# A change to a kernel

A Trainium2 kernel in raw Bass for eight cores. Each change is traced through the code before it is run; then its result is given, and at the end why.

## The inputs

From the reference program:

~~~python
D_MODEL = 2048
BATCH = 8
SEQ = 2048
DEPTH = 1
D_ATT = D_MODEL // 2
ATT_HEAD_DIM = 128
N_ATT_HEADS = D_ATT // ATT_HEAD_DIM
Q_BLOCK = 128
D_SSD = D_MODEL
SSD_HEAD_DIM = 64
N_SSD_HEADS = D_SSD // SSD_HEAD_DIM
SSD_GROUPS = 8
D_STATE = 128
CONV_K = 4
CHUNK = 128
D_XBC = D_SSD + 2 * SSD_GROUPS * D_STATE
D_MIX = D_ATT + D_SSD
PROJ_SIZES = (D_ATT, D_ATT, D_ATT, N_ATT_HEADS, D_ATT, D_SSD, D_XBC, N_SSD_HEADS)
D_PROJ = sum(PROJ_SIZES)
NORM_EPS = 1e-5
kernel_name = "fox_ssd_parallel_heads_deepnorm"
def setup_inputs(seed: int = 0) -> dict:
    key = jax.random.key(seed)
    ks = jax.random.split(key, 12)
    beta = (8.0 * DEPTH) ** -0.25
    x = jax.random.normal(ks[0], (BATCH, SEQ, D_MODEL), jnp.float32)
    w_in = jax.random.normal(ks[1], (DEPTH, D_MODEL, D_PROJ), jnp.float32) * D_MODEL ** -0.5
    b_forget = 2.0 + 0.5 * jax.random.normal(ks[2], (DEPTH, N_ATT_HEADS), jnp.float32)
    conv_w = jax.random.normal(ks[3], (DEPTH, CONV_K, D_XBC), jnp.float32) * CONV_K ** -0.5
    conv_b = 0.02 * jax.random.normal(ks[4], (DEPTH, D_XBC), jnp.float32)
    dt0 = jnp.exp(jax.random.uniform(ks[5], (DEPTH, N_SSD_HEADS), jnp.float32,
                                     math.log(1e-3), math.log(1e-1)))
    dt_bias = dt0 + jnp.log(-jnp.expm1(-dt0))
    a_log = jnp.log(jax.random.uniform(ks[6], (DEPTH, N_SSD_HEADS), jnp.float32, 1.0, 16.0))
    d_skip = 1.0 + 0.1 * jax.random.normal(ks[7], (DEPTH, N_SSD_HEADS), jnp.float32)
    ssd_norm_w = 1.0 + 0.1 * jax.random.normal(ks[8], (DEPTH, D_SSD), jnp.float32)
    w_out = jax.random.normal(ks[9], (DEPTH, D_MIX, D_MODEL), jnp.float32) * (D_MIX ** -0.5) * beta
    ln_g = 1.0 + 0.1 * jax.random.normal(ks[10], (DEPTH, D_MODEL), jnp.float32)
    ln_b = 0.02 * jax.random.normal(ks[11], (DEPTH, D_MODEL), jnp.float32)
    return {"x": x, "w_in": w_in, "b_forget": b_forget, "conv_w": conv_w, "conv_b": conv_b,
            "dt_bias": dt_bias, "a_log": a_log, "d_skip": d_skip, "ssd_norm_w": ssd_norm_w,
            "w_out": w_out, "ln_g": ln_g, "ln_b": ln_b}
~~~

## The kernel

This version passes the check below. Parts that the changes do not touch are left out, as marked.

~~~python
import math
import numpy as np
import concourse.bass as bass
import concourse.mybir as mybir
from concourse.bass_utils import run_bass_kernel_spmd
F32 = mybir.dt.float32
BF16 = mybir.dt.bfloat16
AF = mybir.ActivationFunctionType
ALU = mybir.AluOpType
L = 2048
D = 2048
NCORES = 8
SCALE = 1.0 / math.sqrt(128.0)
ALPHA = 2.0 ** 0.25
EPS = 1e-5
Q0, K0, V0, F0, ZA0, ZS0, XBC0, DT0 = 0, 1024, 2048, 3072, 3080, 4104, 6152, 10248
FM = ("xs0", "xs1", "B", "C", "k", "q")
def fm_cols(kind, i):
    return {"xs0": XBC0 + i * 256, "xs1": XBC0 + i * 256 + 128, "B": XBC0 + 2048 + i * 128,
            "C": XBC0 + 3072 + i * 128, "k": K0 + i * 128, "q": Q0 + i * 128}[kind]
def wpack_plan():
    offs = {}
    o = 0
    offs["fdt"] = o
    o += 16 * 64
    for i in range(8):
        for kind in FM:
            offs[(kind, i)] = o
            o += 2048
        for j in range(4):
            offs[("tok%d" % j, i)] = o
            o += 2048
    return offs, o
def make_wpack(w_in):
    offs, tot = wpack_plan()
    wp = np.zeros((128, tot), np.float32)
    w3 = w_in.reshape(16, 128, w_in.shape[1])
    blk = np.zeros((16, 128, 64), np.float32)
    blk[:, :, 0:8] = w3[:, :, F0:F0 + 8]
    blk[:, :, 32:64] = w3[:, :, DT0:DT0 + 32]
    wp[:, 0:1024] = blk.transpose(1, 0, 2).reshape(128, 1024)
    for i in range(8):
        for kind in FM:
            c = fm_cols(kind, i)
            o = offs[(kind, i)]
            wp[:, o:o + 2048] = w3[:, :, c:c + 128].transpose(1, 0, 2).reshape(128, 2048)
        t = np.concatenate([w3[:, :, V0 + i * 128:V0 + (i + 1) * 128], w3[:, :, ZA0 + i * 128:ZA0 + (i + 1) * 128],
                            w3[:, :, ZS0 + i * 256:ZS0 + (i + 1) * 256]], axis=2)
        for j in range(4):
            o = offs[("tok%d" % j, i)]
            wp[:, o:o + 2048] = t[4 * j:4 * j + 4].transpose(1, 0, 2).reshape(128, 2048)
    return wp
CP_FIELDS = [("prm", 8), ("dskip", 32), ("convw", 128), ("convb", 32), ("ident", 128), ("e127", 128),
             ("rst", 512), ("normw", 2048), ("lng", 2048), ("lnb", 2048)]
def cp_layout():
    offs = {}
    o = 0
    for n, w in CP_FIELDS:
        offs[n] = (o, w)
        o += w
    return offs, o
def make_cpack(b_forget, conv_w, conv_b, dt_bias, a_log, d_skip, ssd_norm_w, ln_g, ln_b):
    offs, tot = cp_layout()
    cp = np.zeros((128, tot), np.float32)
    def put(name, arr):
        o, w = offs[name]
        cp[:, o:o + w] = arr
    put("ident", np.eye(128, dtype=np.float32))
    e = np.zeros((128, 128), np.float32)
    e[127, :] = 1.0
    put("e127", e)
    rst = np.ones((128, 512), np.float32)
    rst[32:64, 0::128] = 0.0
    put("rst", rst)
    prm = np.zeros((128, 8), np.float32)
    prm[0:8, 0] = b_forget
    prm[32:64, 0] = dt_bias
    prm[:, 1] = 1.0
    prm[0:32, 1] = -1.0
    prm[32:64, 2] = a_log
    prm[:, 3] = -0.5
    prm[:, 4] = EPS
    put("prm", prm)
    put("dskip", np.tile(d_skip[None, :], (128, 1)))
    put("convw", conv_w.T.reshape(32, 128, 4).transpose(1, 0, 2).reshape(128, 128))
    put("convb", conv_b.reshape(32, 128).T)
    put("normw", np.tile(ssd_norm_w[None, :], (128, 1)))
    put("lng", np.tile(ln_g[None, :], (128, 1)))
    put("lnb", np.tile(ln_b[None, :], (128, 1)))
    return cp
NSLOT = 10
PROJ = (0, 1, 2)
SB, PV0, PV1, YB, CBK = 3, 4, 5, 6, 7
KORD = ("k", "xs0", "q", "xs1", "B", "C", "tok0", "tok1", "tok2", "tok3")
CONVS = ("xs0", "xs1", "B", "C")
OFF0 = (0, 0, 4, 12)
LAST = 31
def on_pe(s):
    return s < 4 or s == LAST
def unit_order():
    first = [("fdt", 0), ("k", 0), ("xs0", 0), ("q", 0), ("xs1", 0), ("tab", 0), ("k", 1), ("xs0", 1), ("q", 1),
             ("fdt", 1), ("xs1", 1), ("B", 0), ("B", 1), ("C", 0), ("tab", 1), ("C", 1)]
    first += [("tok%d" % tt, q) for q in (0, 1) for tt in range(4)]
    rest = []
    for s in range(2, 32):
        kinds = ["k", "xs0", "q", "xs1", "tok0", "B", "tok1", "C", "tok2", "tok3"]
        if s < 4:
            kinds = ["fdt"] + kinds[:4] + ["tab"] + kinds[4:]
        elif s % 4 == 0:
            kinds = ["k", "xs0", "q", "xs1", "B", "C", "tok0", "tok1", "tok2", "tok3"]
        rest += [(kind, s) for kind in kinds]
    return first + rest
UNITS = unit_order()
PLACE, UCOUNT, VORD, FORD, XORD = {}, {}, {}, {}, {}
def count_units():
    place = units = 0
    for u in UNITS:
        PLACE[u] = place
        place += 2 if u[0] == "tab" else 1
        if u[0] in ("xs0", "xs1", "B") and on_pe(u[1]):
            XORD[u] = len(XORD)
        if u[0] != "tab":
            units += 1
            UCOUNT[u] = units
        if u[0] in CONVS:
            VORD[u] = len(VORD)
        if u[0] in ("xs0", "xs1"):
            FORD[u] = len(FORD)
    for t in range(16):
        for n in range(4):
            PLACE[("out", t, n)] = place
            place += 1
count_units()
KEPT = {u: sum(w[1] % 4 < 3 for w in VORD if VORD[w] <= VORD[u]) for u in VORD}
def kept_before(v):
    return sum(w[1] % 4 < 3 for w in VORD if VORD[w] < v)
def nk(s):
    return 4 * (s % 4) + 4
ABASE = [sum(nk(x) for x in range(s)) for s in range(33)]
PRO_ACT = [(q, n) for q in range(4) for n in ("x", "e", "l", "cd", "de", "ea", "ln", "et") if q or n != "et"]
PRO_DVE = [(q, n) for q in range(4) for n in ("ab", "sp", "lg", "cy", "cs", "tk", "G", "gr", "df", "dt", "mx", "nb", "bo", "eb")
           if not (n == "cy" and q == 0) and not (n == "gr" and q == 3) and not (n in ("bo", "eb") and q == 0)]
PA = {k: n + 1 for n, k in enumerate(PRO_ACT)}
PD = {k: n + 1 for n, k in enumerate(PRO_DVE)}
def chunk(n):
    s = n // 4
    return s, s // 4, n % 16, n % 4
def states(n):
    return n + 1 - (n + 1) // 16
def offs(n):
    return n + 1 - (n // 16 + 1)
def slot_table():
    queue = list(range(10)) + [0, 1, 2, 3, 4, 5, 6, 10, 11, 12, 7, 8, 9]
    while len(queue) < 83:
        queue.append(queue[-13])
    before, held = {}, {}
    for n, k in enumerate(queue):
        before[n] = held.get(k)
        held[k] = n
    nth = [sum(q == queue[n] for q in queue[:n + 1]) for n in range(83)]
    return queue, before, nth
QUEUE, BEFORE, NTH = slot_table()
def tr_bank(x):
    return YB if x % 2 == 0 else CBK
def tr_ahead(n, bank):
    s = n // 4
    if n % 4 or s == 1 or not on_pe(s):
        return []
    steps = (0, 1) if s == 0 else (s,)
    return [u for u in XORD if u[1] in steps and tr_bank(XORD[u]) == bank]
def block_done(n):
    i, kind = n // 10, KORD[n % 10]
    return UCOUNT[("tok3" if kind[:3] == "tok" else kind, 4 * i + 3)]
def free_bank(place_of):
    kind = place_of[0]
    if kind == "out":
        return (("res", 4 * place_of[1] + place_of[2] + 1),)
    s = place_of[1]
    if kind == "fdt":
        return (("pro_act", PA[(s, "x")]),)
    if kind == "k":
        return (("kT", s + 1),)
    if kind == "q":
        return (("qT", s + 1),)
    if kind in CONVS:
        return (("acc", VORD[place_of] + 1),)
    t = 4 * s + int(kind[3:]) + 1
    return (("tz", t), ("gz", t))
FREE = {}
def count_banks():
    for u, place in PLACE.items():
        if u[0] == "tab":
            FREE[place] = (("pro_dve", PD[(u[1], "tk")]),)
            FREE[place + 1] = (("pro_act", PA[(u[1], "cd")]), ("pro_dve", PD[(u[1], "df")]))
        else:
            FREE[place] = free_bank(u)
count_banks()
UNIT = 3.46
STEP = 41.0
TILE = 20.8
GROUPS0 = [(0, 4), (4, 8), (8, 12), (12, 14)] + [(j, j + 1) for j in range(14, 24)]
GROUPS = [(4 * j, 4 * j + 4) for j in range(6)]
STREAM = [(0, 1), "k", (0, 2), (0, 3), "xs0", "q", "xs1", (1, 0), (1, 1), (1, 2), (1, 3), "B", "C",
          "tok0", "tok1", "tok2", "tok3", (2, 0), (2, 1), (2, 2), (2, 3)]
def mm(n):
    return n * 0.000421 + 0.0015
def act(n, scalars=0, total=False):
    return 0.19 + 0.095 * scalars + n * 0.000833 + (0.19 if total else 0.0)
def dve(n, scalars=0, mode=1):
    return (n / mode + 148) / 960.0 + 0.05 * scalars
def pool(n, two=True):
    return (0.6 if n == 1 else 0.2 if two else 0.35) + n * (0.0021 if two else 0.0011)
class Agenda:
    NOTICE = {"pe": 1.12, "act": 0.17, "dve": 0.17, "pool": 0.17, "sp": 0.22}
    def __init__(self):
        self.pieces = {}
    def add(self, eng, rank, length, piece, after=(), move=None):
        assert piece not in self.pieces, piece
        self.pieces[piece] = (eng, rank, length, [p for p in after if p is not None], move)
    def order(self):
        index = {p: n for n, p in enumerate(self.pieces)}
        left, then = {}, {p: [] for p in self.pieces}
        for p, (eng, rank, length, after, move) in self.pieces.items():
            left[p] = len(after)
            for x in after:
                then[x].append(p)
        ready = {p: 0.0 for p in self.pieces}
        open_ = {e: [] for e in self.NOTICE}
        free = {e: 0.0 for e in self.NOTICE}
        wire = {"pool": 0.0, "sp": 0.0}
        lists = {e: [] for e in self.NOTICE}
        for p in self.pieces:
            if not left[p]:
                open_[self.pieces[p][0]].append(p)
        while any(open_.values()):
            best = None
            for e, waiting in open_.items():
                if waiting:
                    t = max(free[e], min(ready[p] for p in waiting))
                    if best is None or t < best[0]:
                        best = (t, e)
            t, e = best
            can = [p for p in open_[e] if ready[p] <= t]
            p = min(can, key=lambda x: (self.pieces[x][1], index[x]))
            open_[e].remove(p)
            eng, rank, length, after, move = self.pieces[p]
            free[e] = end = t + length
            if move is not None:
                size, rate, late = move
                begin = max(end, wire[e])
                us = size / (rate * 1000.0)
                if e == "sp" and wire["pool"] > begin:
                    us += min(3.0 * us + 3.0, wire["pool"] - begin)
                wire[e] = begin + us
                end = begin + us + 1.6 + late
            elif e == "pe":
                end += 0.2 if p[0] not in ("unit", "out") or p[-1] in (3, 24) else 0.0
            else:
                end += 0.1 if e == "act" else 0.06
            lists[e].append(p)
            for x in then[p]:
                other = self.pieces[x][0]
                ready[x] = max(ready[x], end + (0.0 if e == other == "pe" else self.NOTICE[other]))
                left[x] -= 1
                if not left[x]:
                    open_[other].append(x)
        assert sum(len(v) for v in lists.values()) == len(self.pieces), "pieces come before themselves"
        return lists
def bank_readers(u):
    kind, s = u[0], u[-1]
    if kind == "tab":
        return [[("tab1", s)], [("cd", s), ("tab2", s)]]
    if kind == "fdt":
        return [[("px", s)]]
    if kind in ("k", "q"):
        return [[(kind, s)]]
    if kind in CONVS:
        return [[("conva", kind, s)]]
    if kind == "out":
        return [[("res", u[1], u[2])]]
    return [[("tokZ", kind, s), ("tokD", kind, s)]]
READERS = {}
for unit_, place_ in PLACE.items():
    for n_, pieces_ in enumerate(bank_readers(unit_)):
        READERS[place_ + n_] = pieces_
def plan():
    g = Agenda()
    add = g.add
    begun, rank_of = {}, {}
    t = 0.0
    for u in UNITS:
        rank_of[u] = t
        if u[0] != "tab":
            t += UNIT
        if u[0] == "tok3":
            if u[1] >= 2:
                t += 4.5
            begun[u[1] + 1] = t
    base = t
    begun[1] = begun[2]
    begun[0] = begun[2] - 4 * UNIT
    def x_piece(q, j):
        if (q, j) == (0, 0):
            return [("start", "act"), ("start", "dve")]
        return [("x3", j)] if q == 3 else [("first", STREAM.index((q, j)))]
    def block_piece(n):
        return ("first", STREAM.index(KORD[n])) if n < 10 else ("slab", n)
    def last_unit(n):
        k = KORD[n % 10]
        return ("unit", "tok3" if k[:3] == "tok" else k, 4 * (n // 10) + 3, 3)
    def tok_ready(kinds, s):
        return [("trc" if on_pe(s) else "tr", kind, s) for kind in kinds]
    def tables(q):
        return [("tab4", q)] + ([("et", q)] if q else [("ln", q)])
    def row_ready(s):
        return ("row", s % 4) if s < 8 else ("copy", s % 4)
    def att_end(s):
        return [("pv", s, nk(s) - 1)] if s >= 0 else []
# ... lines 319 to 344 left out
        prior = None
# ... lines 346 to 513 left out
        before = [last_unit(BEFORE[n])] if BEFORE[n] is not None else tables(3) + [("row", 3)]
        if i > 1 and k < 3:
            before.append(("tokD", ("tok3", "tok0", "tok3")[k], (4 * i - 3, 4 * i - 2, 4 * i - 2)[k]))
        add("pool", rank, 1.0, ("slab", n), before, (1 << 20, 300.0 if i > 1 else 230.0, 0.0))
    for n in range(10):
        add("pool", begun[14 + n] + 8, 1.0, ("wob", n), [("st_att", 9 + n)] + ([("wob", n - 2)] if n >= 2 else []),
            (1 << 20, 200.0, 0.0))
    for kb in range(24):
        if kb < 3:
            add("pool", begun[27] + 10 * kb, 1.0, ("wo", kb), [last_unit(BEFORE[80 + kb])], (1 << 20, 300.0, 0.0))
        elif kb < 14:
            m = kb - 2
            add("pool", begun[28 + m // 4] + m % 4, 1.0, ("wo", kb), [("unit", "tok3", 28 + m // 4, 3)], (1 << 20, 300.0, 0.0))
        else:
            add("sp", base - 60 + kb - 14, 0.5, ("wo", kb), [last_unit(70 + kb - 14), ("wob", kb - 14)], (1 << 19, 300.0, 0.0))
    late = [("st_att", 30), ("st_att", 31), ("st_y", 126), ("st_y", 127)]
    def mix(t):
        before = [("st_att", 28 + t // 4), ("st_y", 112 + t)]
        if t == 0:
            before += [("unit", "tok3", 28, 3)]
        elif t < 3:
            before += [("fin", "C", 31), ("fin", "B", 31)]
        else:
            before += [("out", t - 3, 3) + (GROUPS if t > 3 else GROUPS0)[-1]]
        add("sp", base - 70 if t == 0 else base + t * TILE - 40, 4.0, ("mix", t), before, (786432, 120.0, 6.0))
    def x_in(t):
        before = [("out_", t - 4)] if t >= 4 else [("unit", "tok3", 31, 3)] if t < 2 else late
        add("sp", base + t * TILE - 5, 0.5, ("x", t), before, (1 << 20, 300.0, 0.0))
    for t in range(3):
        mix(t)
    for t in range(4):
        x_in(t)
    add("sp", base + 16, 1.0, ("ln",), late, (2 << 20, 300.0, 0.0))
    for t in range(16):
        b = base + t * TILE
        for n in range(4):
            prior = READERS.get(PLACE[("out", t, n)] - 3, [])
            for a, c in (GROUPS if t else GROUPS0):
                add("pe", 1e6 + b + n * 5.2 + 0.05 * a, (c - a) * mm(512), ("out", t, n, a, c),
                    [("mix", t)] + [("wo", j) for j in range(a, c)] + list(prior))
                prior = [("out", t, n, a, c)]
            last = prior[0]
            add("dve", b + n * 5.2, dve(512) + 0.69, ("res", t, n), [last, ("x", t)] + ([("stat", t - 2)] if t >= 2 else []))
        if t < 15:
            add("dve", b + 21, 0.45, ("stat", t), [("res", t, n) for n in range(4)] + ([("norm", t - 2)] if t >= 2 else []))
            add("pool", b + 21, pool(1), ("rstd", t), [("stat", t)])
            add("dve", b + 22, dve(2048, 2, 2) + dve(2048), ("norm", t), [("rstd", t), ("ln",)])
            add("pool", b + 22, pool(2048), ("bias", t), [("norm", t)])
            add("sp", b + 23, 0.5, ("out_", t), [("bias", t)], (1 << 20, 300.0, 0.0))
            if t + 4 < 16:
                x_in(t + 4)
        else:
            add("dve", b + 21, 0.3, ("laststat",), [("res", t, n) for n in range(4)])
            add("act", b + 21, 0.3, ("lastsqrt",), [("laststat",)])
            add("dve", b + 22, 5.5, ("last",), [("lastsqrt",)])
            add("sp", b + 23, 1.5, ("last_",), [("last",)])
        if t + 3 < 16:
            mix(t + 3)
        if t == 13:
            add("act", b + 22, 1.6, ("table",), [("norm", 13)])
    return g.order()
class Gate:
    def __init__(self, e, sems):
        self.e = e
        self.sems = sems
        self.passed = {}
    def wait_ge(self, name, count):
        if count > self.passed.get(name, 0):
            self.passed[name] = count
            self.e.wait_ge(self.sems[name], count)
def build_program():
    nc = bass.Bass("TRN2", target_bir_lowering=False)
    woffs, wtot = wpack_plan()
    w0tot = 1024 + 10 * 2048
    coffs, ctot = cp_layout()
    x_tok = nc.dram_tensor("x_tok", [L, D], F32, kind="ExternalInput").ap()
    xT = nc.dram_tensor("xT", [4, 4, 128, 2048], F32, kind="ExternalInput").ap()
    wpack = nc.dram_tensor("wpack", [128, w0tot], F32, kind="ExternalInput").ap()
    whalf = nc.dram_tensor("whalf", [7, 10, 2, 128, 1024], F32, kind="ExternalInput").ap()
    w_out = nc.dram_tensor("w_out", [24, 2, 128, 1024], F32, kind="ExternalInput").ap()
    cpack = nc.dram_tensor("cpack", [128, ctot], F32, kind="ExternalInput").ap()
    out = nc.dram_tensor("out", [L, D], F32, kind="ExternalOutput").ap()
    mixd = nc.dram_tensor("mixd", [L, 3072], BF16, kind="Internal").ap()
    growd = nc.dram_tensor("growd", [16, 8, L], F32, kind="Internal").ap()
    arowd = nc.dram_tensor("arowd", [16, 16, 32, 128], F32, kind="Internal").ap()
    wob = nc.dram_tensor("wob", [10, 128, D], BF16, kind="Internal").ap()
    cur = [(nc.sbuf_base + 31) // 32 * 32]
    cnt = [0]
    def place(off, shape, dtype, name):
        cnt[0] += 1
        return nc.alloc_sbuf_tensor_at("%s_%d" % (name, cnt[0]), list(shape), dtype, offset=off)
    def alloc(shape, dtype, name):
        nb = int(np.prod(shape[1:])) * (2 if dtype == BF16 else 4)
        off = cur[0]
        cur[0] = (off + nb + 31) // 32 * 32
        assert cur[0] <= nc.sbuf_top, "SBUF overflow at %s: %d of %d" % (name, cur[0], nc.sbuf_top)
        return place(off, shape, dtype, name)
    def ring(n, shape, dtype, name):
        return [alloc(shape, dtype, name) for i in range(n)]
    xoff = cur[0]
    xq = [alloc([128, 16, 512], BF16, "xq") for _ in range(4)]
    slots = [alloc([128, 2048], BF16, "slab") for _ in range(NSLOT)]
    coff = cur[0]
    U = ring(3, [128, 515], F32, "u")
    ACC = ring(3, [128, 512], F32, "acc")
    cend = cur[0]
    cst = alloc([128, 200], F32, "cst")
    def cc(name, a=0, b=None, rows=128):
        o, w = coffs[name]
        return cst[0:rows, o + a:o + (w if b is None else b)]
    pr2 = alloc([128, 4], F32, "pr2")
    loff = cur[0]
    KT = ring(5, [128, 512], BF16, "kT")
    VV = ring(5, [128, 4, 130], BF16, "V")
    QT = ring(2, [128, 512], BF16, "qT")
    GZA = ring(2, [128, 4, 128], BF16, "gza")
    GZ = ring(2, [128, 4, 256], BF16, "gz")
    BTr = ring(2, [128, 512], BF16, "BT")
    CTr = ring(2, [128, 512], BF16, "CT")
    XSF = ring(2, [128, 512], BF16, "xsf")
    BTOK = ring(2, [128, 4, 128], BF16, "btok")
    XTOK = ring(2, [128, 4, 256], BF16, "xtok")
    TZ = ring(2, [128, 384], F32, "tz")
    HAL = [alloc([128, 4], F32, "hal") for i in range(4)]
    ROWB_OFF = cur[0]
    ROWB = ring(3, [128, 512], F32, "rowb")
    DEC = ring(2, [128, 512], BF16, "dec")
    assert cur[0] - ROWB_OFF == 8192
    CB = ring(2, [128, 128], BF16, "cb")
    XDD = ring(2, [128, 256], BF16, "xdd")
    xd = alloc([128, 256], F32, "xd")
    T1 = ring(3, [128, 256], F32, "t1")
    car = alloc([128, 256], F32, "carry")
    PRV = ring(2, [128, 256], BF16, "prev")
    SS = ring(4, [128, 2], F32, "ss")
    YN = ring(2, [128, 256], BF16, "yn")
    nw = alloc([128, 256], F32, "normw")
    GBC_OFF = cur[0]
    GBC = ring(2, [128, 512], F32, "gbc")
    TT = ring(2, [128, 512], F32, "T")
    PB = ring(3, [128, 512], BF16, "P")
    OA = ring(2, [128, 2, 130], F32, "oa")
    RI = ring(4, [128, 2], F32, "rinv")
    ATT = ring(2, [128, 4, 128], BF16, "att")
    G_tok = alloc([128, 16, 8], F32, "G_tok")
    boff = alloc([128, 24, 8], F32, "boff")
    etab = alloc([128, 16, 8], F32, "etab")
    gref = alloc([128, 4, 8], F32, "gref")
    ea = alloc([128, 16, 32], F32, "ea")
    cd = alloc([128, 16, 32], F32, "cd")
    dtde = alloc([128, 16, 32], F32, "dtde")
    nb = alloc([128, 16, 32], F32, "nb")
    st6 = alloc([128, 2, 24], F32, "st6")
    mv = alloc([128, 2, 4], F32, "mv")
    idb = alloc([128, 128], BF16, "idb")
    poff = cur[0]
    sp_, e_, cs = [alloc([64, 512], F32, "ptmp") for _ in range(3)]
    rst = alloc([64, 512], F32, "rst")
    idn = alloc([128, 256], F32, "idn")
    fdtw = alloc([128, 1024], BF16, "fdtw")
    tokt = alloc([128, 4, 128], F32, "tokt")
    tmp2 = alloc([128, 4, 32], F32, "tmp2")
    lend = cur[0]
    assert lend - poff >= 3 * 4096
    slots += [place(poff + k * 4096, [128, 2048], BF16, "slab") for k in range(3)]
    sf = place(GBC_OFF, [128, 1024], F32, "sf")
    sx = place(ROWB_OFF, [128, 2048], F32, "sx")
    wo = [slots[QUEUE[80 + n]] for n in range(3)]
    wo += [place(xoff + n * 4096, [128, 2048], BF16, "wo") for n in range(1, 12)]
    wo += [slots[QUEUE[70 + n]] for n in range(10)]
    mT = [(place(oa, [128, 16, 128], BF16, "mTa"), place(ob, [128, 8, 128], BF16, "mTb"))
          for oa, ob in ((xoff, poff + 3 * 4096), (coff, coff + 4096), (coff + 6144, coff + 6144 + 4096))]
    assert poff + 3 * 4096 + 2048 <= nc.sbuf_top and coff + 2 * 6144 <= cend
    o = (loff + 31) // 32 * 32
    xt = [place(xoff + (12 + 2 * k) * 4096, [128, D], F32, "xt") for k in range(2)]
    xt += [place(o + k * 8192, [128, D], F32, "xt") for k in range(2)]
    lng = place(o + 16384, [128, D], F32, "lng")
    lnb = place(o + 24576, [128, D], F32, "lnb")
    assert o + 32768 <= lend
    banks = [nc.alloc_psum_tensor("bank%d" % i, [128, 512], F32) for i in range(8)]
    order = plan()
    cw2 = cc("convw")
    cb2 = cc("convb")
    def conv_block(kind, i):
        return (2 * i, 2 * i + 1, 16 + i, 24 + i)[CONVS.index(kind)]
    def conv_out(kind, s):
        if kind == "B":
            return BTr[s % 2]
        if kind == "C":
            return CTr[s % 2]
        return XSF[FORD[(kind, s)] % 2]
    def tok_part(kind, s):
        if kind == "B":
            return BTOK[s % 2][:, :, :]
        return XTOK[s % 2][:, :, (0 if kind == "xs0" else 128):(128 if kind == "xs0" else 256)]
    def v4(ap2d):
        return ap2d.rearrange("p (a b) -> p a b", a=4)
    def wide(ap2d, n):
        return ap2d.unsqueeze(2).to_broadcast([128, 4, n])
    def halves(tile, src):
        return tile[:, :].rearrange("p (a w) -> p a w", a=2), src.rearrange("a p w -> p a w")
    def nth_load(s):
        return (s - 4 - s % 2) // 2 + 1
    def wait_tok(g, kinds, s):
        for kind in kinds:
            if on_pe(s):
                g.wait_ge("trc", XORD[(kind, s)] + 1)
            else:
                g.wait_ge("d_tr_%s%d" % (kind, s % 2), 16 * nth_load(s))
    def wait_tables(g, q):
        g.wait_ge("pro_act", PA[(q, "et" if q else "ln")])
        g.wait_ge("pro_dve", PD[(q, "eb" if q else "nb")])
    def wait_rows(g, i, q):
        if i < 2:
            g.wait_ge("d_row%d" % q, 32)
        else:
            g.wait_ge("d_rows%d" % q, 32)
    def wait_piece(g, q, j):
        if (q, j) == (0, 0):
            g.wait_ge("cast_act", 3)
            g.wait_ge("cast_dve", 3)
        else:
            g.wait_ge("d_xq%d_%d" % (q, j), 16)
    def wait_block(g, n):
        g.wait_ge("d_slot%d" % QUEUE[n], 16 * NTH[n])
    def wo_landed(kb):
        if kb >= 3:
            return "d_wo%d" % kb, 16
        return "d_slot%d" % QUEUE[80 + kb], 16 * NTH[80 + kb]
    def rows(i):
        return (slice(0, 1), [1, 128, 512]) if i < 2 else (slice(0, 16), [16, 8, 512])
    names = ["unit", "score", "pv", "cb", "y", "st", "trp", "tabT", "tabE", "out",
             "cast_act", "pro_act", "kT", "qT", "u", "acc", "tanh", "tz", "P", "dec", "sq", "prv", "trc", "sqrt",
             "cast_dve", "pro_dve", "fin", "gz", "T", "oam", "oaf", "att", "cbc", "mt", "car", "t1a", "t1",
             "rs1", "yn", "rinv", "res", "bn", "mean", "norm", "normed", "last", "setup",
             "halo", "hal", "mask", "sel", "xdd", "xd", "cm", "t1x", "uu", "rs2", "rstd", "bias",
             "d_cst", "d_sf", "d_sx0", "d_sx1", "d_tab", "d_nw", "d_ln"]
    names += ["tap%d" % k for k in range(3)]
    names += ["d_row%d" % q for q in range(4)] + ["d_rows%d" % q for q in range(4)]
    names += ["d_xq%d_%d" % (q, j) for q in range(4) for j in range(4) if (q, j) != (0, 0)]
    names += ["d_slot%d" % k for k in range(13)] + ["d_wo%d" % k for k in range(3, 24)]
    names += ["d_tr_%s%d" % (k, r) for k in ("xs0", "xs1", "B") for r in range(2)]
    names += ["d_rowb%d" % k for k in range(3)]
    names += ["d_%s%d" % (k, r) for k in ("gbc", "st_att", "st_y", "wob", "out") for r in range(2)]
    names += ["d_mT%d" % k for k in range(3)] + ["d_xt%d" % k for k in range(4)] + ["d_outq%d" % k for k in range(3)]
    sems = {n: nc.alloc_semaphore("s_" + n) for n in names}
    def pe_program(e):
        g = Gate(e, sems)
        def take_bank(place):
            for name, count in FREE.get(place - 3, ()):
                g.wait_ge(name, count)
            return banks[PROJ[place % 3]]
        for piece in order["pe"]:
            what = piece[0]
            if what == "unit":
                kind, s, j = piece[1:]
                i, q = s // 4, s % 4
                bk = take_bank(PLACE[(kind, s)])
                wait_piece(g, q, j)
                if kind[:3] == "tok":
                    n = 10 * i + 6 + j
                    tt = int(kind[3:])
                    wait_block(g, n)
                    sv = slots[QUEUE[n]][:, :].rearrange("p (k w) -> p k w", w=512)
                    for k in range(4):
                        ins = e.matmul(bk[:, :], xq[q][:, 4 * j + k, tt * 128:(tt + 1) * 128], sv[:, k, :],
                                       start=j == 0 and k == 0, stop=j == 3 and k == 3)
                else:
                    if kind == "fdt":
                        w, sl = 64, fdtw
                        g.wait_ge("cast_act", 1)
                        g.wait_ge("cast_dve", 1)
                    else:
                        w, n = 128, 10 * i + KORD.index(kind)
                        sl = slots[QUEUE[n]]
                        wait_block(g, n)
                    sv = sl[:, :].rearrange("p (k w) -> p k w", w=w)
                    for k in range(4):
                        ins = e.matmul(bk[0:w, :], sv[:, 4 * j + k, :], xq[q][:, 4 * j + k, :],
                                       start=j == 0 and k == 0, stop=j == 3 and k == 3)
                if j == 3:
                    ins.then_inc(sems["unit"], 1)
            elif what == "tr":
                kind, s = piece[1:]
                x = XORD[(kind, s)]
                v = banks[tr_bank(x)].bitcast(BF16)
                src = conv_out(kind, s)
                g.wait_ge("fin", VORD[(kind, s)] + 1)
                g.wait_ge("trc", x - 1)
                if s >= 2 and tr_bank(x) == YB:
                    g.wait_ge("t1", 4 * s)
                elif s >= 2:
                    g.wait_ge("cbc", 4 * s)
                    g.wait_ge("car", states(4 * s - 1))
                g.wait_ge("setup", 4)
                for c in range(4):
                    ins = e.transpose(v[:, c * 128:(c + 1) * 128], src[:, c * 128:(c + 1) * 128], idb[:, :])
                ins.then_inc(sems["trp"], 1)
            elif what == "tabT":
                q = piece[1]
                bk = take_bank(PLACE[("tab", q)])
                g.wait_ge("d_tab", 32)
                g.wait_ge("pro_dve", PD[(q, "cs")])
                for c in range(4):
                    e.transpose(bk[:, c * 128:c * 128 + 64], cs[:, c * 128:(c + 1) * 128], idn[0:64, 0:64])
                    ins = e.transpose(bk[:, c * 128 + 64:c * 128 + 128], sp_[:, c * 128:(c + 1) * 128], idn[0:64, 0:64])
                ins.then_inc(sems["tabT"], 1)
            elif what == "tabE":
                q = piece[1]
                bk = take_bank(PLACE[("tab", q)] + 1)
                g.wait_ge("pro_dve", PD[(q, "tk")])
                e.matmul(bk[:, 0:256], idn[:, 128:256], tokt[:, :, 0:64], start=True, stop=True).then_inc(sems["tabE"], 1)
            elif what == "score":
                s, kb = piece[1:]
                q, a, j = s % 4, ABASE[s] + kb, kb - 4 * (s % 4)
                c0 = max(j, 0) * 128
                if a > 0:
                    if kb > 4 * q or kb == 0:
                        g.wait_ge("T", 4 * s + max(j, 0))
                    else:
                        g.wait_ge("P", a)
                g.wait_ge("qT", s + 1)
                g.wait_ge("kT", s - q + kb // 4 + 1)
                kt = KT[(s - q + kb // 4) % 5]
                e.matmul(banks[SB][:, c0:512], kt[:, (kb % 4) * 128:(kb % 4 + 1) * 128], QT[s % 2][:, c0:512],
                         start=True, stop=True).then_inc(sems["score"], 1)
            elif what == "pv":
                s, kb = piece[1:]
                q, a, j = s % 4, ABASE[s] + kb, kb - 4 * (s % 4)
                v = VV[(s - q + kb // 4) % 5]
                p = PB[a % 3]
                if j < 0:
                    g.wait_ge("P", a + 1)
                else:
                    g.wait_ge("mask", 4 * s + j + 1)
                g.wait_ge("tz", 4 * (s - q + kb // 4) + kb % 4 + 1)
                g.wait_ge("setup", 4)
                if kb == 0:
                    g.wait_ge("oaf", 2 * s)
                if j == 0 and q > 0:
                    g.wait_ge("oam", 2 * (s - s // 4))
                for b in ((0, 1) if j < 2 else (1,)):
                    for jj in (2 * b, 2 * b + 1):
                        if jj < j:
                            continue
                        first = (kb == 0 or kb == 4 * q) and jj == 2 * b
                        final = (kb == 4 * q - 1 and jj == 2 * b + 1) or (j == 2 * b + 1 and jj == j)
                        ins = e.matmul(banks[PV0 + b][:, (jj % 2) * 130:(jj % 2) * 130 + 129],
                                       p[:, jj * 128:(jj + 1) * 128], v[:, kb % 4, 0:129], start=first, stop=final)
                ins.then_inc(sems["pv"], 1)
            elif what == "cb":
                n = piece[1]
                s, i, c, cq = chunk(n)
                ck = slice(cq * 128, (cq + 1) * 128)
                g.wait_ge("fin", VORD[("B", s)] + 1)
                g.wait_ge("fin", VORD[("C", s)] + 1)
                g.wait_ge("cbc", n)
                g.wait_ge("car", states(n - 1))
                for u in tr_ahead(n, CBK):
                    g.wait_ge("trc", XORD[u] + 1)
                e.matmul(banks[CBK][:, 0:128], BTr[s % 2][:, ck], CTr[s % 2][:, ck], start=True,
                         stop=True).then_inc(sems["cb"], 1)
            elif what == "ya" or (what == "y" and piece[1] % 16 == 0):
                n = piece[1]
                s, i, c, cq = chunk(n)
                mt, x_ = DEC[n % 2], XTOK[s % 2]
                g.wait_ge("mt", n + 1)
                wait_tok(g, ("xs0", "xs1"), s)
                g.wait_ge("t1", n)
                for u in tr_ahead(n, YB):
                    g.wait_ge("trc", XORD[u] + 1)
                for h in range(4):
                    ins = e.matmul(banks[YB][:, h * 64:(h + 1) * 64], mt[:, h * 128:(h + 1) * 128],
                                   x_[:, cq, h * 64:(h + 1) * 64], start=h == 0, stop=h == 3 and c == 0)
                if c == 0:
                    ins.then_inc(sems["y"], 1)
            elif what == "y":
                n = piece[1]
                s, i, c, cq = chunk(n)
                ck = slice(cq * 128, (cq + 1) * 128)
                g.wait_ge("prv", states(n - 1))
                e.matmul(banks[YB][:, 256:512], CTr[s % 2][:, ck], PRV[n % 2][:, :], start=False,
                         stop=True).then_inc(sems["y"], 1)
            elif what == "st":
                n = piece[1]
                s, i, c, cq = chunk(n)
                g.wait_ge("xdd", states(n))
                wait_tok(g, ("B",), s)
                g.wait_ge("cbc", n + 1)
                e.matmul(banks[CBK][:, 128:384], BTOK[s % 2][:, cq, :], XDD[n % 2][:, :], start=True,
                         stop=True).then_inc(sems["st"], 1)
            elif what == "out":
                t, n, a, b = piece[1:]
                bk = take_bank(PLACE[("out", t, n)])
                ma, mb = mT[t % 3]
                g.wait_ge("d_mT%d" % (t % 3), 32 * (t // 3 + 1))
                for j in range(a, b):
                    name, count = wo_landed(j)
                    g.wait_ge(name, count)
                    ins = e.matmul(bk[:, :], ma[:, j, :] if j < 16 else mb[:, j - 16, :],
                                   wo[j][:, n * 512:(n + 1) * 512], start=j == 0, stop=j == 23)
                if b == 24:
                    ins.then_inc(sems["out"], 1)
# ... lines 917 to 1368 left out
        def load_x(q, j):
            e.dma_start(out=xq[q][:, 4 * j:4 * j + 4, :],
                        in_=xT[q, j].rearrange("p (a b) -> p a b", b=512)).then_inc(sems["d_xq%d_%d" % (q, j)], 16)
# ... lines 1372 to 1483 left out
        def wait_late():
            g.wait_ge("att", 64)
            g.wait_ge("yn", 128)
            g.wait_ge("d_st_att0", 256)
            g.wait_ge("d_st_att1", 256)
            g.wait_ge("d_st_y0", 1024)
            g.wait_ge("d_st_y1", 1024)
# ... lines 1491 to 1640 left out
~~~

## The check

Each version is built for the chip and then run in the instruction-level simulator with its race detector on. The run must end, and the outputs must be finite and agree with the reference within bounds. A version can fail by a data race, a semaphore race, a deadlock, NaN or inf, wrong values, a read of memory that it has not written, or a refusal by the build. The simulator fills memory that was never written with NaN and refuses most reads of bytes that still belong to an earlier tile.

## Change 1, to the kernel above

~~~diff
--- before.py
+++ after.py
@@ -96,7 +96,7 @@
 OFF0 = (0, 0, 4, 12)
 LAST = 31
 def on_pe(s):
-    return s < 4 or s == LAST
+    return s < 2 or s == LAST
 def unit_order():
     first = [("fdt", 0), ("k", 0), ("xs0", 0), ("q", 0), ("xs1", 0), ("tab", 0), ("k", 1), ("xs0", 1), ("q", 1),
              ("fdt", 1), ("xs1", 1), ("B", 0), ("B", 1), ("C", 0), ("tab", 1), ("C", 1)]
@@ -713,7 +713,7 @@
     def halves(tile, src):
         return tile[:, :].rearrange("p (a w) -> p a w", a=2), src.rearrange("a p w -> p a w")
     def nth_load(s):
-        return (s - 4 - s % 2) // 2 + 1
+        return (s - 2 - s % 2) // 2 + 1
     def wait_tok(g, kinds, s):
         for kind in kinds:
             if on_pe(s):
~~~

### Trace

1. Hunks.
- `on_pe` drops from `s < 4 or s == LAST` to `s < 2 or s == LAST`. It touches `XORD`, `tr_bank`, `tr_ahead`, `tok_ready`, `wait_tok`, banks YB and CBK, semaphores `trp`, `trc` and `d_tr_*`, and the "fdt"/"tab" steps only if they use it.
- `nth_load` subtracts 2 in place of 4. It touches the wait values of `d_tr_xs0/xs1/B` 0 and 1.

2. Load numbers. Steps not on PE are now 2..30. Even steps are 2, 4, ..., 30, odd ones 3, 5, ..., 29.
- `(s - 2 - s % 2) // 2 + 1` gives s=2: 1, s=3: 1, s=4: 2, s=5: 2, s=16: 8, s=29: 14, s=30: 15.
- Each step makes one load per kind on parity `s % 2`, so the nth load of a name reaches 16·n.
- The wait `16 * nth_load(s)` for s=2 is 16, met only by the full count of step 2's DMA. The Trainium skill's DMA page requires the whole multiple of 16, and this is one. The numbering closes. Had the 4 stayed, s=2 would have given 0 and no wait; the second hunk prevents that.

3. `XORD`. It counts xs0, xs1, B on PE, in `UNITS` order: (xs0,0)=0, (xs1,0)=1, (xs0,1)=2, (xs1,1)=3, (B,0)=4, (B,1)=5. Step 31 has xs0 before xs1 before B: 6, 7, 8 (formerly 12, 13, 14). Does any bank parity move? `x % 2` gives YB, CBK, YB for step 31, as 12, 13, 14 did. Six fewer is even, so nothing moves.

4. PE "tr" for step 31. x=6 waits `trc` 5, x=7 waits 6, x=8 waits 7. Each is the copy of x-2, the last transpose before it in the same bank. YB also waits `t1` ≥ 124, CBK waits `cbc` ≥ 124 and `car` ≥ states(123) = 124 - 7 = 117. So earlier readers of these banks are finished. Do chunks of step 31 wait for the copies? `tr_ahead(124, YB)` has s=31, `on_pe`, steps (31,): x=6 and 8, waits 7 and 9. CBK: x=7, wait 8. The total `trc` is 9, reachable.

5. Steps 0 and 1. `tr_ahead(0, YB)` takes steps 0 and 1: x=0, 2, 4; CBK 1, 3, 5. `y`/`cb` of chunk 0 therefore wait for `trc` 5 and 6. All early transposes leave the two banks before the first y or cb matmul.

6. Steps 2 and 3 in PSUM. `tr_ahead(8, ...)` and `tr_ahead(12, ...)` now return [] because `not on_pe(s)`. Does anything in YB or CBK still need that wait? No PE transpose writes there for these steps. `cb` n=8 waits `cbc` 8 and `car` states(7)=8; `ya` n=8 waits `t1` 8. Those cover the preceding evacuations, as at s=4.

7. Readers of the tokens. `ya` calls `wait_tok(g, ("xs0", "xs1"), s)`: for s=2 this is `d_tr_xs00` ≥ 16 and `d_tr_xs10` ≥ 16. `st` waits `d_tr_B0` ≥ 16. The same branch is taken by the scheduler in `tok_ready`, whose piece name becomes "tr". `Gate` drops only waits of 0 or less and waits already passed under the same name, and the values rise with s. On PE, no `XORD` lookup for s=2 or 3 remains: "tr" pieces need `XORD`, but `wait_tok` tests `on_pe` first.

8. The writers are in lines left out (plan 346 to 513, the copy engines' programs, sp_program). Does the first load into `XTOK[0]` at s=2 wait for step 0's readers? Before, the first such load was s=4, over step 2's bytes, so a wait indexed by s would fit; whether one has a constant in it cannot be seen. The same holds for the `XSF` reuse: `FORD % 2` makes xs0 alternate with xs1, so the conv of step 3 must wait for step 2's DMA read. These are not judged.

9. Semaphore sharing. Step 4's load on `d_tr_xs00` must not rise before step 2's is fully counted. Its destination `XTOK[0]` is read by step 2's `ya`, which waits for 16. If step 4's load waits for those readers, the increments are ordered; the issuing lines are left out.

10. Crossbar. A DMA transpose needs 2-byte data, an SBUF target and a partition count that is a multiple of 16, and two transposing streams may not overlap, by the Trainium skill's DMA page. `XSF`, `BTr`, `XTOK`, `BTOK` are BF16 on 128 partitions, and the steps added have the same shapes as step 4's. Which queue issues them is left out. Ordinary x and row loads beside a transpose need nothing, by the same page.

11. Deadlock. `plan()` asserts that all pieces can be ordered, with "tr" before its consumers through `tok_ready`. On PE the change removes six `tr` pieces with their waits, and adds or raises waits on DMA counts. No printed wait points backwards.

12. Weighing. Both hunks agree with each other, parity and counts hold from step 0 to 31, and every printed consumer switches branch through `on_pe`. The riskiest new access is the read of `XTOK[0]` at chunk 8, closed by `g.wait_ge("d_tr_%s%d" % (kind, s % 2), 16 * nth_load(s))` with value 16. The residual risk is a start constant in the unseen buffer-reuse waits, a race if present. The forecast is a pass.

Verdict before the run: it passes the check (chance of passing: 71 in 100).

### Result

The version passed the check. It also gave the right result on a Trainium2 chip.

## Why change 1 passed

A near version failed with a data race:

~~~text
RaceCondition: Single-core race (core 0)
READ(xtok_47_89) without proper synchronization with prior op WRITE(xtok_47_89) that updates s_d_tr_xs10 to 16, but this READ only waited on s_d_tr_xs10 >= 0. The prior op is SDMA packets on HWDGE queue of SP (qSPDynamicHW) engines 0,1,2,3,4,5,6,7,8,9,10,11,12,13,14,15 (#36 on engine 0).
Prior Instruction I-24259 :  SP DmaTransposeAnt out=[dt.bfloat16@xtok_47_89_set+128:[[1024, 128], [256, 4], [1, 128]]] in=[dt.bfloat16@xsf_44_86_set:[[512, 128], [1, 512]]] tile_src_rows=16 tile_src_cols=128  update:S[s_d_tr_xs10]+=16
[cut]
~~~

From that version to this one:

~~~diff
--- before.py
+++ after.py
@@ -714,5 +714,5 @@
         return tile[:, :].rearrange("p (a w) -> p a w", a=2), src.rearrange("a p w -> p a w")
     def nth_load(s):
-        return (s - 4 - s % 2) // 2 + 1
+        return (s - 2 - s % 2) // 2 + 1
     def wait_tok(g, kinds, s):
         for kind in kinds:
~~~

The easy place to break is the wait for transposed tokens of steps 2 and 3. With `return s < 2 or s == LAST` those steps leave the `trc` branch of `wait_tok` and use `g.wait_ge("d_tr_%s%d" % (kind, s % 2), 16 * nth_load(s))`. The changed line `return (s - 2 - s % 2) // 2 + 1` gives 1 for both steps, so the wait is 16, the full count of the first load on each name. At s=30 it gives 15.

In the near version `(s - 4 - s % 2) // 2 + 1` gives 0 at s=2 and s=3. `Gate.wait_ge` issues nothing for 0, since `count > self.passed.get(name, 0)` is false. The message shows this: a read of `xtok` "only waited on s_d_tr_xs10 >= 0" after an SP `DmaTransposeAnt` that adds 16. That is `XTOK[0]` with the `xs1` half (offset 128), first loaded at step 2. `ya` of chunk 8 is a printed reader of it; which read the message reports is cut.

The rule is in the DMA page of the Trainium skill: only the full 16 means that all data has landed. In the opening kernel the same formula was sound, because step 4 was the first load and steps 2 and 3 waited on `trc`.

The trace in hindsight. The forecast was right. Step 2 decided it: it computed 1 for s=2 and s=3, and said that the old constant "would have given 0 and no wait", which is the near version's fault. Recounted: six fewer `tr` pieces (four `e.transpose` calls each), step 31 at 6, 7, 8, `states(123)` = 117, waits 7, 8 and 9 on `trc`.

Steps 8, 9 and 10 rested on left-out lines. The pass settles for the simulator the reuse of `XTOK` and `XSF` and the order of increments on one semaphore; the right result on the chip supports it there. The message names SP as the queue of the transpose it shows, which step 10 left open.

To carry over. When a change moves the first step that uses a DMA path, recompute the load-number formula at the new first steps of both parities: a result of 0 there means no wait at all.
